# A change to a kernel

A Trainium2 kernel in raw Bass. Each change is traced through the code before it is run; then its result is given, and at the end why.

## The inputs

From the reference program:

~~~python
D_MODEL = 1024
BATCH = 1
SEQ = 512
DEPTH = 2
DEC_BATCH = 8
DEC_SEQ = 4
PAST_LEN = 1024
PAGE_SIZE = 128
N_ATTN_LAYERS = (DEPTH + 1) // 2
N_CONV_LAYERS = DEPTH // 2
A_WIDTH = D_MODEL // 2
HD_A = 64
H_A = A_WIDTH // (2 * HD_A)
DK_A = 2 * HD_A
DV_A = 2 * HD_A
B_WIDTH = D_MODEL - A_WIDTH
CONV_B_WIDTH = 31
C_WIDTH = D_MODEL
CONV_C_WIDTH = 3
IN_EVEN = 3 * A_WIDTH + 2 * B_WIDTH
N_GROUPS = 4
EXPERTS_PER_GROUP = 8
N_EXPERTS = N_GROUPS * EXPERTS_PER_GROUP
TOP_K_IN_GROUP = 2
F_EXPERT = 512
MOE_BLOCK = 128
Q_BLOCK = 128
ALIBI_MAX = 8.0
EPS = 1e-6
NEG_BIG = -1e30
kernel_name = 'hybrid_diffattn_conformer_shortconv_hmoe_step'
~~~

The reference program's inputs, by name, type and shape:

~~~text
x_prompt: float32 [1, 512, 1024]
x_sample: float32 [8, 4, 1024]
cache_k: float32 [1, 80, 128, 4, 128]
cache_v: float32 [1, 80, 128, 4, 128]
state_conv_b: float32 [1, 8, 30, 512]
state_conv_c: float32 [1, 8, 2, 1024]
page_table: int32 [8, 8]
c_prompt: float32 [1, 1024]
c_sample: float32 [8, 1024]
norm_mix_g: float32 [2, 1024]
norm_ffn_g: float32 [2, 1024]
w_ada: float32 [2, 1024, 6144]
b_ada: float32 [2, 6144]
w_in_a: float32 [1, 1024, 2560]
q_norm_g: float32 [1, 2, 64]
k_norm_g: float32 [1, 2, 64]
lam_q1: float32 [1, 64]
lam_k1: float32 [1, 64]
lam_q2: float32 [1, 64]
lam_k2: float32 [1, 64]
subln_g: float32 [1, 128]
convb_w: float32 [1, 31, 1, 512]
convb_b: float32 [1, 512]
convb_ln_g: float32 [1, 512]
convb_ln_b: float32 [1, 512]
w_out_a: float32 [1, 1024, 1024]
w_in_c: float32 [1, 1024, 3072]
convc_w: float32 [1, 3, 1, 1024]
w_out_c: float32 [1, 1024, 1024]
w_group: float32 [2, 1024, 4]
b_group: float32 [2, 4]
w_router: float32 [2, 1024, 32]
b_router: float32 [2, 32]
w_gate_up: float32 [2, 32, 1024, 1024]
w_down: float32 [2, 32, 512, 1024]
~~~

## The kernel

This version passes the check below. Parts that the changes do not touch are left out, as marked.

~~~python
from contextlib import ExitStack
import numpy as np
import concourse.bass as bass
from concourse import mybir
F32 = mybir.dt.float32
I32 = mybir.dt.int32
ALU = mybir.AluOpType
ACT = mybir.ActivationFunctionType
AX = mybir.AxisListType.X
P = 128
D = 1024
KD = D // P
TP, NSEQ, TS = 512, 8, 4
NS = NSEQ * TS
T = TP + NS
NT = TP // P + 1
LS = NT - 1
# ... lines 18 to 22 left out
E, G, EG = 32, 4, 8
# ... lines 24 to 34 left out
NR = E + G
MODS = 6
SLOT = 4096
NSLOT = 6
# ... lines 39 to 77 left out
    to = np.arange(64)
# ... lines 79 to 95 left out
W_G, W_YB, W_SC, W_GS = 0, 1024, 2048, 8192
W_RA, W_RB = 9760, 8448
assert W_RA + KD * NS <= W_N and W_RB + KD * NS <= W_G2 and R_EX + 6 * 48 <= W_BP and W_G2 + D <= W_RA
def hybrid_step(nc, a, o):
    with ExitStack() as ctx:
# ... lines 101 to 104 left out
        ring = sb("ring", [P, NSLOT, SLOT])
        X = sb("X", [P, NT, D])
        Hb = sb("Hb", [P, NT, D])
        hT = sb("hT", [P, KD, T])
        W = sb("W", [P, W_N])
        C = sb("C", [P, NC])
        modT = sb("modT", [P, 2 * MODS * KD, 9])
        scT = sb("scT", [P, 4, KD, 9])
        wr = sb("wr", [P, 2, KD, NR])
        rb = sb("rb", [P, 2, NR])
# ... lines 115 to 121 left out
        idx = sb("idx", [P, 2, NT], I32)
        wts = sb("wts", [P, 2, NT])
        late = sb("late", [P, 1])
        ps = ctx.enter_context(nc.psum_tensor("ps", [P, 8, 512], F32))
        x_dram = nc.dram_tensor("x_rows", (XR, D), F32).ap()
        ident, ones, upper = C[:, C_ID:C_ID + P], C[:, C_ONE:C_ONE + P], C[:, C_UP:C_UP + P]
# ... lines 128 to 140 left out
        def bank(b, *dims, rows=P, at=0):
            v = ps[0:rows, b, at:at + int(np.prod(dims))]
            if len(dims) == 1:
                return v
            n = "abcd"[:len(dims)]
            return v.rearrange(f"p ({' '.join(n)}) -> p {' '.join(n)}", **dict(zip(n, dims)))
        uT, uS = w(W_U, 4, PAD + TP), w(W_US, 4, NSEQ, PAD + TS)
        cv, V, raw, sg = w(W_CV, 4, T), w(W_V, NT, 512), w(W_RAW, 3, 512), w(W_SG, T)
        hflat = Hb[:, :, :].rearrange("p a b -> p (a b)")
        QT = hflat[:, 0:H * T].rearrange("p (h t) -> p h t", h=H)
        KT = hflat[:, H * T:2 * H * T].rearrange("p (h t) -> p h t", h=H)
        sq = hflat[:, 2 * H * T:2 * H * T + 512]
        zT = hflat[:, 0:KD * T].rearrange("p (c t) -> p c t", c=KD)
        vS, vK, vN = w(W_VS, KD, NSEQ, 2 + TS), w(W_VK, KD, 2), w(W_VN, KD, NS)
        xg, xT = w(W_XG, 2, D), w(W_XT, 2, KD, P)
        hh, hhT, yh = w(W_HH, 2, 256), w(W_HT, 2, 2, P), w(W_Y, 2, 512)
        xg2, xT2 = w(W_XG2, D, rows=XC), w(W_XT2, KD, XC)
# ... lines 158 to 163 stand in the diff
            if i < 2:
                return hflat[0:r, D * at:D * at + D]
            if i < LS:
                return W[0:r, D * (at - 4):D * (at - 4) + D]
            return tflat[0:r, D * (1 + k):D * (2 + k)]
        def store_rows(eng, at, y, done_sem, parts=2):
            r, n = P // parts, D // parts
            for z in range(parts):
                eng.dma_start(x_dram[at, n * z:n * z + n], y[r * z:r * z + r, :]).then_inc(done_sem, 16)
        SMP_U, SMP_QKV, SMP_WO, SMP_IN = 0, 2, (5, 13), 7
        smp_rows = (W[0:P, W_RB:W_RB + 512], W[0:P, W_RB + 512:W_RB + 1024], sq)
        smp_rows_wo = (W[0:P, W_GS + D:W_GS + D + 512], W[0:P, 3072:3584])
        smp_done = [W[0:P, at:at + 4 * 3 * NS].rearrange("p (q s t) -> p q s t", q=4, s=3) for at in (W_RB + 1024, W_RB)]
        def rows(i):
            return P if i < LS else NS
        def toks(i):
            return slice(P * i, P * i + rows(i))
        def mod(l, m):
            return modT[:, MODS * KD * l + KD * m:MODS * KD * l + KD * m + KD, :]
        slot_in = [sem(f"slot_in{s}") for s in range(NSLOT)]
        v_in = [sem(f"v_in{j}") for j in range(2)]
        phase_end = sem("phase_end")
        S = {n: sem(n) for n in (
            "params_in x_in page_in c_tr c_ev smp_mm smp_ok ada_mm row_ok row_tr prm_tr lam_sum lam_exp ada_ev "
# ... lines 188 to 192 left out
            "bch_mm cg_ok z_ok vs_in vs_tr vs_ok vo_tr vo_ok dve carried rows_set pad_set c_in misc_in route_in").split()}
        per_layer = dict(rms1_sum=NT, rms1_root=1, rms1_inv=1, rms2_sum=NT, rms2_root=NT, xn_a=2, xn_d=3, tr1=KD + 1,
                         ev1a=4, ev1d=5, gate_mm=1, gate_ev=4, wo_mm=2 * NT, wo_mul=2 * NT, wo_add=2 * NT, bc_mm=1,
                         bc_ev=8, rep_ok=4, h_ok=NT, disp=32 * NT, tr2=2 * LS + 1, ev2a=2 * LS + 1, lg_mm=1,
                         r_dif=1, r_exp=1, r_ok=1, cnt_mm=1, idx_ok=1, bounds=1, gate2_mm=1,
                         gate2_ev=4, y_w1=NT, y_add=NT)
        L = {n: sem(n) for n in per_layer}
        def layer_wait(eng, l, name, n):
            eng.wait_ge(L[name], per_layer[name] * l + n)
        M = {n: sem("m_" + n) for n in "xt_mm xa_ok xd_ok g0_mm gu_mm silu_ok h_ok ht_mm ht_ok down_mm y_ok".split()}
# ... lines 203 to 263 left out
        def _(sp):
            def load(s, src):
                sp.dma_start(ring[:, s, :].rearrange("p (k n) -> p k n", k=KD), src).then_inc(slot_in[s], 16)
# ... lines 267 to 273 left out
            for s, col in enumerate((3, 4, 0, 1, 2)):
                if s >= 2:
                    sp.wait_ge(S["ada_mm"], s - 1)
                load(s, wina[:, :, 512 * col:512 * col + 512])
            sp.wait_ge(S["ada_mm"], ADA0)
            ada_load(ADA0)
            wouta = a["w_out_a"][0].rearrange("(k p) n -> p k n", p=P)
            for l in range(2):
                for dst, src in ((rb[:, l, 0:G], a["b_group"][l:l + 1, :].to_broadcast([P, G])),
                                 (rb[:, l, G:NR], a["b_router"][l:l + 1, :].to_broadcast([P, E])),
                                 (wr[:, l, :, 0:G], a["w_group"][l].rearrange("(k p) n -> p k n", p=P)),
                                 (wr[:, l, :, G:NR], a["w_router"][l].rearrange("(k p) n -> p k n", p=P))):
                    sp.dma_start(dst, src).then_inc(S["route_in"], 16)
            sp.wait_ge(S["page_in"], 16)
            ck = a["cache_k"][0].rearrange("n r h d -> n r (h d)")
            cvd = a["cache_v"][0].rearrange("n r h d -> n r (h d)")
            def cache(s, n, src):
                for g in range(NPG):
                    page = sp.value_load(pgt[0:1, n * NPG + g:n * NPG + g + 1], min_val=0, max_val=a["cache_k"].shape[1] - 1)
                    sp.dma_start(ring[:, s, 512 * g:512 * g + 512], src[page, :, :]).then_inc(slot_in[s], 16)
            sp.wait_ge(S["u_mm"], 4)
            cache(0, 0, ck)
            cache(1, 1, ck)
            for n in range(ADA0 + 1, ADA):
                if n < ADA0 + 4:
                    sp.wait_ge(S["tok_mm"], NT * (n - ADA0))
                else:
                    sp.wait_ge(S["ada_mm"], n - 3)
                ada_load(n)
            sp.wait_ge(S["ada_mm"], ADA - 3)
            load(5, wouta[:, :, 0:512])
            sp.wait_ge(S["ada_mm"], ADA)
            load(4, wouta[:, :, 512:1024])
            for n in range(2, NSEQ):
                sp.wait_ge(S["sp_kt"], 8 * (n - 1))
                cache(n % 2, n, ck)
            for n in (6, 7):
                sp.wait_ge(S["sp_kt"], 8 * (n + 1))
                cache(n % 2, n, cvd)
            def experts(l):
                gu = a["w_gate_up"][l].rearrange("e (p k) n -> e p k n", p=P)
                dn = a["w_down"][l].rearrange("e (k p) n -> e p k n", p=P)
                def part(e, j, k):
                    src = gu[e, :, 4 * k:4 * k + 4, :] if k < 2 else dn[e, :, :, :]
# ... lines 318 to 329 stand in the diff
                def rows_in(p, j):
                    sp.wait_ge(M["xt_mm"], pdone(l, p - 2))
                    sp.dma_start(xg[:, j, :], x_dram[bass.ds(P * p, P), :]).then_inc(x_in[j], 16)
                def step(n, j, e, pair=None):
                    sp.wait_ge(M["g0_mm"], done(l, n))
                    part(e, j, 0)
                    sp.wait_ge(M["gu_mm"], done(l, n))
                    part(e, j, 1)
                    if pair is not None:
                        rows_in(*pair)
                    sp.wait_ge(M["down_mm"], done(l, n))
# ... lines 341 to 346 stand in the diff
                    step(4 * q + 1, 1, 3 * EG + q)
                    step(4 * q + 2, 0, q + 1, pair=(2 * q + 3, 1))
                    step(4 * q + 3, 1, EG + q + 1)
                    step(4 * q + 4, 0, 2 * EG + q + 1, pair=None if last else (2 * q + 4, 0))
                with sp.Fori(0, 6) as q:
# ... lines 352 to 354 left out
            def slots_done(l, n):
                for k, name in enumerate(("g0_mm", "gu_mm", "down_mm")):
                    sp.wait_ge(M[name], done(l, n))
# ... lines 358 to 360 left out
            for j in range(2):
                if j:
                    for i in range(NT):
                        sp.wait_ge(y_in[i], 32)
                for k in slots_done(0, E - 2 + j):
                    col = D * k + 512 * j
                    load(3 * j + k, winc[:, :, col:col + 512])
            woutc = a["w_out_c"][0].rearrange("(k p) n -> p k n", p=P)
            sp.wait_ge(S["bch_mm"], 4)
# ... lines 370 to 373 left out
        def _(pe):
            mm, tr = nc.tensor.matmul, nc.tensor.transpose
            def tile8(s):
                return ring[:, s, :].rearrange("p (k n) -> p k n", k=KD)
# ... lines 378 to 382 left out
            for c in range(KD):
                x = tr(ps[:, 7, 9 * c:9 * c + 9], W[0:9, W_C + P * c:W_C + P * c + P], ident[0:9, 0:9])
# ... lines 385 to 387 left out
            def ada_product(n, b):
                pe.wait_ge(slot_in[ada_slot(n)], ada_in(n))
# ... lines 390 to 399 left out
            for n in range(ADA0):
# ... lines 401 to 403 left out
                if n == 0:
# ... lines 405 to 407 left out
                    tr(ps[:, 6, 165:289], W[0:124, 2 * P:3 * P], ident[0:124, 0:124]).then_inc(S["prm_tr"], 1)
                    continue
# ... lines 410 to 415 left out
            def sample_strips(b, src, s):
                for k in range(KD):
                    z = 32 * (k % 4)
                    x = mm(ps[z:z + 32, b, :], src[:, k, TP:T], tile8(s)[:, k, :], start=(k < 4), stop=(k >= 4),
                           skip_group_check=True)
                x.then_inc(S["smp_mm"], 1)
            def strip_turn(to, rowbuf, m):
                return mm(to, rowbuf[:, P * m:P * m + P], C[:, C_SUM:C_SUM + NS], start=True, stop=True)
            def strip_sum(n, to, rowbuf):
                pe.wait_ge(S["smp_ok"], n + 1)
                return mm(to, C[:, C_SUM:C_SUM + NS], rowbuf, start=True, stop=True)
            def norm_transposes(l):
                layer_wait(pe, l, "xn_a", 2)
                layer_wait(pe, l, "xn_d", 3)
                for c in range(KD):
                    if c >= 4:
                        layer_wait(pe, l, "ev1a" if c % 2 == 0 else "ev1d", (c - 4) // 2 + 1)
                    for i in range(4):
                        x = tr(ps[:, c % 4, P * i:P * i + P], Hb[:, i, P * c:P * c + P], ident)
                    x.then_inc(L["tr1"], 1)
                for c in range(KD):
                    x = tr(ps[:, 4, NS * c:NS * c + NS], Hb[0:NS, LS, P * c:P * c + P], ident[0:NS, 0:NS])
# ... lines 438 to 440 left out
            def spread(l, n, src, b0, at=W_RA):
                for c in range(KD):
                    mm(ps[:, b0 + c // 4, P * (c % 4):P * (c % 4) + P], src[:, c, 0:1].to_broadcast([P, P]), ident,
                       start=True, stop=True)
                layer_wait(pe, l, "rep_ok", n)
                for c in range(KD):
                    x = mm(ps[0:NS, b0 + 2 + c // 4, P * (c % 4):P * (c % 4) + P], w(at, KD, NS)[:, c, :], ident,
                           start=True, stop=True)
                return x
            def h_spreads(l):
# ... lines 451 to 472 stand in the diff
            for m in range(4):
                if m >= 2:
                    pe.wait_ge(S["u_ok"], 2 * (m - 1))
                for s in range(2):
                    if m == 0:
                        sample_strips(6 + s, hT, s)
                    ws = tile8(s)[:, :, P * m:P * m + P]
                    for k in range(KD):
                        x = mm(ps[:, 2 * (m % 2) + s, :], ws[:, k, :], hT[:, k, 0:TP], start=(k == 0), stop=(k == KD - 1))
                if m == 0:
                    pe.wait_ge(S["smp_ok"], SMP_U + 2)
# ... lines 484 to 488 left out
            for r in range(2):
                for c in range(4):
                    x = tr(ps[:, 6 + r, 120 * c:120 * c + 120], w(W_RAW + 512 * r, 4, P, rows=120)[:, c, :],
                           ident[0:120, 0:120])
# ... lines 493 to 495 left out
            for u in range(3 * NT):
                s, i = 2 + u // NT, u % NT
                if i == 0:
                    pe.wait_ge(slot_in[s], 32)
                if i == LS - 1:
                    sample_strips(5, hT, s)
                if u >= 4:
                    pe.wait_ge(S["tok_copy"], u - 3)
                if i == LS:
                    x = strip_sum(SMP_QKV + u // NT, ps[0:NS, u % 4, :], sg[:, 0:512] if u < 2 * NT else raw[:, 2, :])
                else:
                    for k in range(KD):
                        x = mm(ps[:, u % 4, :], hT[:, k, toks(i)], tile8(s)[:, k, :], start=(k == 0), stop=(k == KD - 1))
# ... lines 509 to 552 left out
            def norm_sums(h):
                pe.wait_ge(S["on_sq"], h + 1)
                mm(ps[:, 6, :], ones, sq, start=True, stop=True).then_inc(S["on_mm"], 1)
# ... lines 556 to 587 left out
            def key_turns(n, q):
                c = 8 * n + q
                if q == 0:
                    pe.wait_ge(slot_in[n % 2], seq * (n // 2) + seq + 16)
# ... lines 592 to 627 left out
            def weights(g):
# ... lines 629 to 635 left out
                mm(ps[0:NS, 2, 64:128], w(W_S, PAST + NS)[:, PAST:PAST + NS], cm, start=True, stop=True).then_inc(
                    S["sp_pt"], 1)
            def values(i):
# ... lines 639 to 642 left out
                else:
                    pe.wait_ge(slot_in[n % 2], 5 * seq + 16)
# ... lines 645 to 655 left out
            def gather(i):
# ... lines 657 to 662 left out
                for h in range(H):
                    x = mm(ps[:, 3, TS * h:TS * h + TS],
# ... lines 665 to 698 left out
            mm(ps[:, 4, 0:H * NS], ones, sq[:, 0:H * NS], start=True, stop=True).then_inc(S["on_mm"], 1)
            pe.wait_ge(S["on_root"], H + 1)
            h_spreads(0)
            layer_wait(pe, 0, "bc_ev", 4)
            spread(0, 3, mod(0, 2), 0).then_inc(L["gate_mm"], 1)
            meet(pe, 5)
            layer_wait(pe, 0, "gate_ev", 4)
# ... lines 706 to 736 stand in the diff
                    L["cnt_mm"], 1)
                spread(l, 4, mod(l, 5), 0).then_inc(L["gate2_mm"], 1)
                meet(pe, k0)
                def gate_up(xt, j, half, signal):
                    for k in range(4 * half, 4 * half + 4):
                        at = ring[:, 3 * j + half, D * (k % 4):D * (k % 4) + D].rearrange("p (g f) -> p g f", g=2)
                        for z in range(2):
                            x = mm(ps[CAP * z:CAP * z + CAP, 2 + j, :], xt[:, k, :], at[:, :, 256 * z:256 * z + 256],
                                   start=(k == 0), stop=(k == KD - 1))
                    x.then_inc(signal, 1)
                def h_turns(src, j, signal):
                    for k in range(2):
                        x = tr(ps[:, 4 + 3 * j, P * k:P * k + P], src[:, P * k:P * k + P], ident)
                    x.then_inc(signal, 1)
                def down(ht, j, signal):
                    for k in range(FE // P):
                        for z in range(2):
                            at = D * k + 512 * z
                            x = mm(ps[CAP * z:CAP * z + CAP, 5 + j, :], ht[:, k % 2, CAP * (k // 2):CAP * (k // 2) + CAP],
                                   ring[:, 3 * j + 2, at:at + 512], start=(k == 0), stop=(k == FE // P - 1))
                    x.then_inc(signal, 1)
                def pair_turns(lane, count, p):
# ... lines 759 to 762 left out
                    for k in range(KD):
                        x = tr(ps[:, k // 4, P * (k % 4):P * (k % 4) + P], xg[:, lane, k:D:KD], ident)
                    x.then_inc(M["xt_mm"], 1)
                def landed(j, k, p):
                    pe.wait_ge(slot_in[3 * j + k], p * 16 + (base_in[l][3 * j + k] + 16))
                def step(n, j, p, lane, nxt=None):
                    def one_pass(c):
# ... lines 770 to 772 left out
                        for k in range(KD):
                            x = tr(ps[:, 0, XC * k:XC * k + XC], xg2[:, k:D:KD], ident[0:XC, 0:XC])
                        x.then_inc(F["products"], 1)
                        pe.wait_ge(F["dve"], c * 4 - 3)
                        pe.wait_ge(M["h_ok"], done(l, n - 2))
# ... lines 778 to 788 left out
                        tr(ps[:, 4 + 3 * j, 0:P], hh2, ident).then_inc(F["products"], 1)
# ... lines 790 to 801 left out
                    pe.wait_ge(M["h_ok"], done(l, n - 2))
# ... lines 803 to 811 left out
                    pe.wait_ge(M["h_ok"], done(l, n))
# ... lines 813 to 847 left out
            for c in range(KD):
                if c >= 2:
                    pe.wait_ge(S["z_ok"], c - 1)
                for s in range(3):
                    r = 3 * (c // 4) + s
                    if c % 4 == 0:
                        pe.wait_ge(slot_in[r], in0[r] + 16 * PAIRS + 16)
                        if s:
                            pe.wait_ge(S["smp_ok"], SMP_IN + r)
# ... lines 857 to 860 left out
                if c % 4 == 0:
                    pe.wait_ge(S["smp_ok"], SMP_IN + 3 * (c // 4) + 3)
# ... lines 863 to 878 left out
        def _(act):
            fn = nc.scalar.activation
            def copy(out, src, **k):
                return fn(out, src, ACT.Copy, **k)
# ... lines 883 to 893 left out
            act.dma_start(X[0:NS, LS, :], a["x_sample"].rearrange("s t d -> (s t) d")).then_inc(S["x_in"], 16)
# ... lines 895 to 904 left out
            fn(W[0:9, W_C:W_C + D], W[0:9, W_C:W_C + D], ACT.Silu).then_inc(S["c_ev"], 1)
            act.wait_ge(S["c_tr"], 1)
            copy(cT[:, :, 0:9], bank(7, KD, 9)).then_inc(S["c_ev"], 1)
# ... lines 908 to 913 left out
            def ada_row(n, b, at):
                act.wait_ge(S["ada_mm"], n + 1)
                copy(w(at, 512), ps[:, b, :]).then_inc(S["row_ok"], 1)
# ... lines 917 to 922 left out
            def rms(l, r):
# ... lines 924 to 927 left out
                root(st[:, 8:8 + NT], st[:, 0:NT], D).then_inc(L[f"rms{r}_root"], 1)
            def h_rows(l):
                layer_wait(act, l, "bc_mm", 1)
                for n, at in enumerate((W_AP, W_AS, W_BP, W_BS)):
                    r = NS if n % 2 else P
                    for z in range(2):
                        copy(w(at + 512 * z, 512, rows=r), ps[0:r, 2 * n + z, :]).then_inc(L["bc_ev"], 1)
            def norm(l):
# ... lines 936 to 941 left out
                for i in range(2):
                    fn(Hb[:, i, :], X[:, i, :], ACT.Copy, scale=st[:, 16 + i:17 + i]).then_inc(L["xn_a"], 1)
# ... lines 944 to 948 left out
            def sample_row(n, b, to):
                act.wait_ge(S["smp_mm"], n + 1)
                copy(to, ps[:, b, :]).then_inc(S["smp_ok"], 1)
            def gates(l, name, to=w(W_G, D), to_s=w(W_GS, D, rows=NS), b=4):
                layer_wait(act, l, name + "_mm", 1)
                for z in range(2):
                    copy(to[:, 512 * z:512 * z + 512], ps[:, b + z, :]).then_inc(L[name + "_ev"], 1)
                    copy(to_s[:, 512 * z:512 * z + 512], ps[0:NS, b + 2 + z, :]).then_inc(L[name + "_ev"], 1)
# ... lines 957 to 963 left out
            act.dma_start(x_dram.rearrange("(n p) d -> p n d", p=P), X[:, 0:1, :].to_broadcast([P, XR // P, D])).then_inc(
# ... lines 965 to 968 left out
            for m in range(4):
# ... lines 970 to 973 left out
                fn(sg[:, TP:T], ps[:, 4, 64 * m + NS:64 * m + 2 * NS], ACT.Sigmoid).then_inc(S["u_sig"], 1)
# ... lines 975 to 979 left out
            for u in range(3 * NT):
# ... lines 981 to 990 left out
                if u >= 2 * NT:
                    copy(V[0:r, i, :], ps[0:r, u % 4, :]).then_inc(S["tok_copy"], 1)
# ... lines 993 to 999 left out
                copy(raw[0:r, u % 3, :], ps[0:r, u % 4, :]).then_inc(S["tok_copy"], 1)
# ... lines 1001 to 1012 left out
            copy(so[0:PAD, 0:512], ps[0:PAD, 6, :]).then_inc(S["uo_ev"], 1)
            copy(so[0:NS, 512:1024], ps[0:NS, 4, :]).then_inc(S["uo_ev"], 1)
            ada_row(4, 7, W_AR)
            for c in range(4):
# ... lines 1017 to 1019 left out
                fn(w(W_RAW, 2, T)[:, c % 2, :], cv[:, c, :], ACT.Square).then_inc(S["ln_sq"], 1)
            act.wait_ge(S["ln_mm"], 5)
            root(sg[:, 0:TP], ps[:, 2, :], 512).then_inc(S["ln_root"], 1)
            root(sg[:, TP:T], ps[:, 3, 0:NS], 512).then_inc(S["ln_root"], 1)
# ... lines 1024 to 1049 left out
            for u in range(4 * H):
# ... lines 1051 to 1057 left out
                copy(w(W_PT, 4, TP)[:, 0:i + 1, P * i:P * i + P], bank(4 + u % 2, i + 1, P)).then_inc(S["at_pt"], 1)
                if i == 3:
# ... lines 1060 to 1062 left out
                    copy(hT[:, h, 0:TP], ps[:, 6, :]).then_inc(S["at_ov"], 1)
                    act.wait_ge(S["at_ov"], h + 1)
                    fn(sq, hT[:, h, 0:TP], ACT.Square).then_inc(S["on_sq"], 1)
# ... lines 1066 to 1072 left out
            def keys(n, qs):
                for q in qs:
# ... lines 1075 to 1077 left out
                    copy(w(W_KT, 2 * H, 512)[:, q, :], ps[:, 4, :]).then_inc(S["sp_eva"], 1)
# ... lines 1079 to 1081 left out
            def weights(g):
# ... lines 1083 to 1085 left out
                copy(w(W_PS, 64 * NPG), ps[:, 3, :]).then_inc(S["sp_ptev"], 1)
                copy(w(W_PS + 64 * NPG, 64, rows=NS), ps[0:NS, 2, 64:128]).then_inc(S["sp_ptev"], 1)
            def values(i):
# ... lines 1089 to 1091 left out
                copy(w(W_OS, 2, 512)[:, i % 2, :], ps[:, 6 + i % 2, :]).then_inc(S["sp_oev"], 1)
# ... lines 1093 to 1106 left out
            meet(act, 4)
            fn(sq[:, 0:H * NS].rearrange("p (h t) -> p h t", h=H), hT[:, 0:H, TP:T], ACT.Square).then_inc(S["on_sq"], 1)
            act.wait_ge(S["on_mm"], H + 1)
            root(w(W_RN, H * NS), ps[:, 4, 0:H * NS], 2 * HD).then_inc(S["on_root"], 1)
            h_rows(0)
# ... lines 1112 to 1131 stand in the diff
                gates(l, "gate2", w(W_G2, D), tflat[0:NS, 0:D], 0)
                meet(act, k0)
                def flat(x):
                    return x.rearrange("p a b -> p (a b)")
                def pair_turned(lane, count, p):
# ... lines 1137 to 1139 left out
                    copy(flat(xT[:, lane, 0:4, :]), ps[:, 0, :]).then_inc(M["xa_ok"], 1)
                def step(n, j, p, lane, nxt=None):
# ... lines 1142 to 1159 left out
                    copy(yh[:, j, :], ps[:, 5 + j, :]).then_inc(M["y_ok"], 1)
# ... lines 1161 to 1170 left out
            def norm_tile(j):
                i, r = in_turn[j], rows(in_turn[j])
                layer_wait(act, 0, "y_add", j + 1)
                fn(Hb[0:r, i, :], X[0:r, i, :], ACT.Square, accum_out=st[0:r, i:i + 1]).then_inc(L["rms1_sum"], 1)
                layer_wait(act, 1, "rms1_sum", j + 1)
                root(st[0:r, 8 + i:9 + i], st[0:r, i:i + 1], D).then_inc(L["rms1_root"], 1)
# ... lines 1177 to 1185 left out
            act.dma_start(w(W_ST, D, rows=16), a["state_conv_c"][0].rearrange("s t c -> (s t) c")).then_inc(S["vs_in"], 16)
# ... lines 1187 to 1190 left out
            for c in range(KD):
# ... lines 1192 to 1198 left out
                copy(g[:, 0:TP], ps[:, 4 * (c % 2) + 1, :]).then_inc(S["cg_ok"], 1)
                if c % 4 == 0:
                    copy(smp_done[c // 4], bank(7 if c < 4 else 3, 4, 3, NS)).then_inc(S["cg_ok"], 1)
            meet(act, 7)
            act.wait_ge(S["vo_tr"], 1)
            for z in range(2):
                copy(tflat[0:2, 512 * z:512 * z + 512], ps[0:2, z, :]).then_inc(S["vo_ok"], 1)
                copy(tflat[0:NS, D + 512 * z:D + 512 * z + 512], ps[0:NS, 2 + z, :]).then_inc(S["vo_ok"], 1)
            act.wait_ge(S["vo_ok"], 4)
            act.dma_start(o["conv_c_prompt"][0, 0], tflat[0:2, 0:D]).then_inc(S["out_dma"], 16)
            for s in range(NSEQ):
                act.dma_start(o["conv_c_sample"][0, s], tflat[TS * s + 2:TS * s + 4, D:2 * D]).then_inc(S["out_dma"], 16)
# ... lines 1211 to 1221 left out
        def _(dve):
# ... lines 1223 to 1241 left out
            def ada_mod(n, b):
                dve.wait_ge(S["row_tr"], n + 1)
                tt(modT[:, 4 * n:4 * n + 4, :], bank(b, 4, 9), b3(bT[:, 4 * n:4 * n + 4], 9), ALU.add).then_inc(S["ada_ev"], 1)
# ... lines 1245 to 1301 left out
            for r in range(2):
                v.tensor_copy(uS[:, :, 4 * r:4 * r + 4, 0:PAD], bank(6 + r, 4, 4, PAD)).then_inc(S["st_ev"], 1)
# ... lines 1304 to 1353 left out
            def norm_scale(h):
# ... lines 1355 to 1357 left out
                stt(out=hT[:, h, 0:TP], in0=hT[:, h, 0:TP], scalar=subg, in1=r, op0=ALU.mult, op1=ALU.mult).then_inc(
# ... lines 1359 to 1421 left out
            def gather(i):
                n = order_v[i]
                dve.wait_ge(S["sp_ot"], i + 1)
                v.tensor_copy(hT[:, 0:H, TP + TS * n:TP + TS * n + TS], bank(3, H, TS)).then_inc(
# ... lines 1426 to 1438 left out
            for i in range(3, NSEQ):
                gather(i)
            meet(dve, 4)
            def repeat(src, at=W_RA):
                v.tensor_copy(w(at, KD, NSEQ, TS), b3(src[:, :, 1:9], TS)).then_inc(L["rep_ok"], 1)
# ... lines 1444 to 1454 stand in the diff
                tt(hv, hv, w(W_BP if i < LS else W_BS, D, rows=r), ALU.add).then_inc(L["h_ok"], 1)
            h_repeats(0)
            dve.wait_ge(S["on_root"], H + 1)
            rn = w(W_RN, H, NS)
            link(v.reciprocal(rn, rn))
            stt(out=hT[:, 0:H, TP:T], in0=hT[:, 0:H, TP:T], scalar=subg, in1=rn, op0=ALU.mult, op1=ALU.mult).then_inc(
                S["on_ok"], 1)
            layer_wait(dve, 0, "bc_mm", 1)
            repeat(mod(0, 2))
# ... lines 1464 to 1482 stand in the diff
                hot, mh = w(R_HOT, 2, NT, E), w(R_MH, 2, NT, E)
                cum = w(R_CUM, NT + 1, E)
                ex, pa, pb = (w(R_EX + 48 * n, 48) for n in range(3))
                bef, far = (w(R_EX + 144 + 32 * n, E) for n in range(2))
                i32, i32m, grpm = (C[:, x:x + E].unsqueeze(1).to_broadcast([P, NT, E]) for x in (C_I32, C_I32M, C_GRPM))
# ... lines 1488 to 1493 left out
                layer_wait(dve, l, "lg_mm", 1)
                dve.wait_ge(S["route_in"], 128)
                link(tt(lg[:, 0:LS, :], bank(5, LS, NR), rb[:, l:l + 1, :].to_broadcast([P, LS, NR]), ALU.add))
                link(tt(lg[0:NS, LS, :], ps[0:NS, 5, NR * LS:NR * NT], rb[0:NS, l, :], ALU.add))
# ... lines 1498 to 1506 left out
                link(tt(me, lg[:, :, G:NR], t1, ALU.add))
                for q, (src, top) in enumerate(((me, v1), (m2, v2))):
# ... lines 1509 to 1540 left out
                v.tensor_copy(idx[:, :, :].rearrange("p k i -> p (k i)"), st[:, 24:24 + 2 * NT]).then_inc(L["idx_ok"], 1)
# ... lines 1542 to 1558 left out
                def step(n, j, p, lane, nxt=None):
# ... lines 1560 to 1574 left out
                    tt(hh[:, j, :], hh[:, j, :], ps[:, 2 + j, 256:512], ALU.mult).then_inc(M["h_ok"], 1)
# ... lines 1576 to 1590 left out
            def norm_tile(j):
# ... lines 1592 to 1594 left out
                ts(Hb[0:r, i, :], X[0:r, i, :], st[0:r, 16 + i:17 + i], None, ALU.mult).then_inc(L["xn_d"], 1)
# ... lines 1596 to 1614 left out
            v.tensor_copy(vS[:, :, :, 0:2], bank(7, KD, NSEQ, 2)).then_inc(S["vs_ok"], 1)
            dve.wait_ge(S["vs_ok"], 1)
            y3s = y3[:, TP:T].rearrange("p (s t) -> p s t", t=TS)
            for c in range(KD):
# ... lines 1619 to 1634 left out
                tt(zT[:, c, TP:T], y3[:, TP:T], smp_done[c // 4][:, c % 4, 0, :], ALU.mult).then_inc(S["z_ok"], 1)
# ... lines 1636 to 1642 left out
        def _(pool):
            g = nc.gpsimd
            meet(pool, 0)
            for u in range(2 * NT):
# ... lines 1647 to 1652 left out
                if u >= NT:
# ... lines 1654 to 1656 left out
                    dst = (o["k_prompt"][0, 0, toks(i)].rearrange("t h d -> t (h d)") if i < LS
                           else o["k_sample"][0].rearrange("s t h d -> (s t) (h d)"))
                    pool.dma_start(dst, raw[0:r, u % 3, :]).then_inc(S["kv_out"], 16)
            for i in range(NT):
                pool.wait_ge(S["tok_copy"], 2 * NT + i + 1)
                dst = (o["v_prompt"][0, 0, toks(i)].rearrange("t h d -> t (h d)") if i < LS
# ... lines 1663 to 1667 left out
            def cache(n):
                for k in range(NPG):
                    page = pool.value_load(pgt[0:1, n * NPG + k:n * NPG + k + 1], min_val=0,
                                           max_val=a["cache_v"].shape[1] - 1)
                    pool.dma_start(ring[:, 2 + n % 2, 512 * k:512 * k + 512], cvp[page, :, :]).then_inc(v_in[n % 2], 16)
# ... lines 1673 to 1675 left out
            cache(0)
            cache(1)
            for n in range(2, 6):
                pool.wait_ge(S["sp_ov"], n - 1)
                cache(n)
# ... lines 1681 to 1688 stand in the diff
                        L["wo_add"], 1)
            pool.wait_ge(S["rows_set"], 16)
            out_add(0)
            def ffn(l, k0):
                layer_wait(pool, l, "h_ok", NT)
                layer_wait(pool, l, "idx_ok", 1)
# ... lines 1695 to 1701 stand in the diff
                meet(pool, k0)
                def step(n, j, p, lane, nxt=None):
                    def one_pass(c):
                        pool.wait_ge(F["products"], c * 4 - 3)
                        carry(pool)
# ... lines 1707 to 1715 left out
                for i in in_turn:
                    for k in range(2):
                        g.indirect_dma_start(out=y_pair(i, k), out_offset=None, in_=x_dram,
                                             in_offset=bass.IndirectOffsetOnAxis(ap=idx[0:rows(i), k, i:i + 1], axis=0),
# ... lines 1720 to 1728 left out
_OUTS = [("y_prompt", (1, TP, D)), ("y_sample", (NSEQ, TS, D)), ("k_prompt", (1, 1, TP, H, P)),
         ("v_prompt", (1, 1, TP, H, P)), ("k_sample", (1, NSEQ, TS, H, P)), ("v_sample", (1, NSEQ, TS, H, P)),
         ("conv_b_prompt", (1, 1, PAD, 512)), ("conv_b_sample", (1, NSEQ, PAD, 512)),
         ("conv_c_prompt", (1, 1, 2, D)), ("conv_c_sample", (1, NSEQ, 2, D))]
# ... lines 1733 to 1738 left out
    given.update(consts=constants(), prompt_bias=prompt_bias(), sample_bias=sample_bias(), slot_numbers=slot_numbers())
# ... lines 1740 to 1747 left out
~~~

## The check

Each version is built for the chip and then run in the instruction-level simulator with its race detector on. The run must end, and the outputs must be finite and agree with the reference within bounds. A version can fail by a data race, a semaphore race, a deadlock, NaN or inf, wrong values, a read of memory that it has not written, or a refusal by the build. The simulator fills memory that was never written with NaN and refuses most reads of bytes that still belong to an earlier tile. The race detector takes semaphore waits and drains, with what follows from them, as order. Queue order serves between TensorE's matmuls and transposes, except in the row-tile case below; on another engine it does not order a compute instruction's write after an earlier compute instruction's read, whatever the distance. It also counts as data races, when nothing orders them, two engines on one PSUM bank and 32-partition quadrant, reads included; two matmuls from different row tiles of one tiling mode into one bank and quadrant; and two Pool instructions in which different Q7 cores both read or both write the same 16 partitions, the cores being counted from each operand's start partition. A wait on an engine's compute instruction covers its earlier compute instructions. Most reads of SBUF or PSUM bytes last written under another tensor's name are refused, padding included.

## Change 1, to the kernel above

~~~diff
--- before.py
+++ after.py
@@ -158,6 +158,14 @@
         hh2, hhT2, yh2 = w(W_HH2, P), w(W_HT2, 4, XC), w(W_Y2, 256)
         tflat = hT[:, :, :].rearrange("p c t -> p (c t)")
         in_turn = (LS,) + tuple(range(LS))
+        out_units = ((0, 0), (1, 0), (0, 1), (1, 1), (0, 2), (1, 2), (0, 3), (0, LS), (1, LS), (1, 3))
+        norm_turn = (0, 1, 2, LS, 3)
+        def whole(i):
+            return out_units.index((1, i)) + 1
+        def h_row(l, i):
+            if l and i < LS:
+                return ring[:, 4, D * i:D * i + D]
+            return Hb[0:P if i < LS else NS, i, :]
         def y_pair(i, k):
             at = 2 * i + k
             r = P if i < LS else NS
@@ -318,12 +326,14 @@
                     sp.dma_start(ring[:, 3 * j + k, :].rearrange("p (k n) -> p k n", k=4), src).then_inc(
                         slot_in[3 * j + k], 16)
                 for s in range(NSLOT):
+                    if l and s == 4:
+                        continue
                     if l == 0 and s < 4:
                         sp.wait_ge(S["sp_ov"], (6, 7, 5, 8)[s])
                     elif l == 0:
-                        layer_wait(sp, 0, "wo_mm", NT if s == 5 else 2 * NT)
+                        layer_wait(sp, 0, "wo_mm", 7 if s == 5 else 2 * NT)
                     elif s < 2:
-                        layer_wait(sp, 1, "wo_mm", NT * (s + 1))
+                        layer_wait(sp, 1, "wo_mm", (7, 2 * NT)[s])
                     else:
                         sp.wait_ge(S["bch_mm"], 4 * (s // 3 + 1))
                     part(EG * (s // 3), s // 3, s % 3)
@@ -341,6 +351,8 @@
                     part(e, j, 2)
                 layer_wait(sp, l, "disp", 32 * NT)
                 rows_in(0, 0)
+                if l:
+                    part(EG, 1, 1)
                 rows_in(1, 1)
                 step(0, 0, 2 * EG, pair=(2, 0))
                 def quad(q, last=False):
@@ -451,22 +463,70 @@
                 spread(l, 1, scT[:, 2 + l, :, :], 0)
                 spread(l, 2, mod(l, 3), 4, W_RB).then_inc(L["bc_mm"], 1)
             def out_proj(l, yT, slots, arrived):
-                for n, s in enumerate(slots):
-                    pe.wait_ge(slot_in[s], arrived[n])
-                    for i in range(NT):
-                        u = n * NT + i
-                        if i == LS - 1:
-                            layer_wait(pe, l, "gate_ev", 4)
-                            sample_strips(4 + n, yT, s)
-                        if u >= 4:
-                            layer_wait(pe, l, "wo_mul", u - 3)
-                        if i == LS:
-                            strip_sum(SMP_WO[l] + n, ps[0:NS, u % 4, :], smp_rows_wo[n]).then_inc(L["wo_mm"], 1)
-                            continue
+                def unit(u):
+                    n, i = out_units[u]
+                    if u < 2:
+                        pe.wait_ge(slot_in[slots[n]], arrived[n])
+                    if u >= 4:
+                        layer_wait(pe, l, "wo_mul", u - 3)
+                    if i == LS:
+                        x = strip_sum(SMP_WO[l] + n, ps[0:NS, u % 4, :], smp_rows_wo[n])
+                    else:
                         for k in range(KD):
-                            x = mm(ps[0:rows(i), u % 4, :], yT[:, k, toks(i)], tile8(s)[:, k, :],
+                            x = mm(ps[:, u % 4, :], yT[:, k, toks(i)], tile8(slots[n])[:, k, :],
                                    start=(k == 0), stop=(k == KD - 1))
-                        x.then_inc(L["wo_mm"], 1)
+                    x.then_inc(L["wo_mm"], 1)
+                def strips(n):
+                    layer_wait(pe, l, "gate_ev", 4)
+                    if n:
+                        pe.wait_ge(S["smp_ok"], SMP_WO[l] + n)
+                    sample_strips(4, yT, slots[n])
+                def h_turns(j):
+                    i = norm_turn[j]
+                    layer_wait(pe, l, "h_ok", j + 1)
+                    if i == LS:
+                        for c in range(KD):
+                            x = tr(ps[:, 4, NS * c:NS * c + NS], h_row(l, LS)[:, P * c:P * c + P], ident[0:NS, 0:NS])
+                        x.then_inc(L["tr2"], 1)
+                        return
+                    layer_wait(pe, l, "gate_ev", 4)
+                    if j:
+                        layer_wait(pe, l, "ev2a", 2 * min(j, 3) + (j > 3))
+                    for c in range(KD):
+                        x = tr(ps[:, 6 + c // 4, P * (c % 4):P * (c % 4) + P], h_row(l, i)[:, P * c:P * c + P], ident)
+                        if c % 4 == 3:
+                            x.then_inc(L["tr2"], 1)
+                def logits(j):
+                    i = norm_turn[j]
+                    layer_wait(pe, l, "ev2a", (2, 4, 6, 7, 9)[j])
+                    for k in range(KD):
+                        x = mm(ps[0:rows(i), 5, NR * i:NR * i + NR], hT[:, k, toks(i)], wr[:, l, k, :],
+                               start=(k == 0), stop=(k == KD - 1))
+                    if j == NT - 1:
+                        x.then_inc(L["lg_mm"], 1)
+                for u in range(3):
+                    unit(u)
+                h_turns(0)
+                unit(3)
+                strips(0)
+                if l == 0:
+                    pe.wait_ge(S["route_in"], 128)
+                logits(0)
+                unit(4)
+                h_turns(1)
+                unit(5)
+                strips(1)
+                logits(1)
+                unit(6)
+                h_turns(2)
+                unit(7)
+                unit(8)
+                unit(9)
+                logits(2)
+                h_turns(3)
+                logits(3)
+                h_turns(4)
+                logits(4)
             norm_transposes(0)
             pe.wait_ge(slot_in[0], 16)
             pe.wait_ge(slot_in[1], 16)
@@ -706,31 +766,6 @@
             out_proj(0, hT, (5, 4), (in0[5], in0[4]))
             def ffn(l, k0):
                 layer_wait(pe, l, "wo_mul", 2 * NT)
-                def logits(i):
-                    layer_wait(pe, l, "ev2a", min(2 * i + 2, 2 * LS + 1))
-                    for k in range(KD):
-                        x = mm(ps[0:rows(i), 5, NR * i:NR * i + NR], hT[:, k, toks(i)], wr[:, l, k, :],
-                               start=(k == 0), stop=(k == KD - 1))
-                    if i == LS:
-                        x.then_inc(L["lg_mm"], 1)
-                if l == 0:
-                    pe.wait_ge(S["route_in"], 128)
-                for i in range(LS):
-                    layer_wait(pe, l, "h_ok", i + 1)
-                    if i >= 2:
-                        layer_wait(pe, l, "ev2a", 2 * i - 2)
-                    for c in range(KD):
-                        x = tr(ps[:, 2 * (i % 2) + c // 4, P * (c % 4):P * (c % 4) + P], Hb[:, i, P * c:P * c + P], ident)
-                        if c % 4 == 3:
-                            x.then_inc(L["tr2"], 1)
-                    if i >= 1:
-                        logits(i - 1)
-                layer_wait(pe, l, "h_ok", NT)
-                for c in range(KD):
-                    x = tr(ps[:, 4, NS * c:NS * c + NS], Hb[0:NS, LS, P * c:P * c + P], ident[0:NS, 0:NS])
-                x.then_inc(L["tr2"], 1)
-                logits(LS - 1)
-                logits(LS)
                 layer_wait(pe, l, "r_ok", 1)
                 mm(ps[:, 6, 0:E * NT + E], ones, w(R_CUM, E * NT + E), start=True, stop=False, skip_group_check=True)
                 mm(ps[:, 6, 0:E * NT], upper, w(R_CC, E * NT), start=False, stop=True, skip_group_check=True).then_inc(
@@ -1112,20 +1147,33 @@
             gates(0, "gate", b=0)
             meet(act, 5)
             def ffn(l, k0):
-                for n in range(2):
-                    sample_row(SMP_WO[l] + n, 4 + n, smp_rows_wo[n])
-                for i in range(NT):
-                    r = rows(i)
-                    layer_wait(act, l, "wo_add", NT + i + 1)
+                def x_root(j):
+                    i, r = norm_turn[j], rows(norm_turn[j])
+                    layer_wait(act, l, "wo_add", whole(i))
                     fn(w(W_SC, D, rows=r), X[0:r, i, :], ACT.Square, accum_out=st[0:r, i:i + 1]).then_inc(L["rms2_sum"], 1)
-                    layer_wait(act, l, "rms2_sum", i + 1)
+                    layer_wait(act, l, "rms2_sum", j + 1)
                     root(st[0:r, 8 + i:9 + i], st[0:r, i:i + 1], D).then_inc(L["rms2_root"], 1)
-                for i in range(LS):
+                def h_turned(j):
+                    i = norm_turn[j]
+                    if i == LS:
+                        layer_wait(act, l, "tr2", 7)
+                        copy(hT[:, :, TP:T], bank(4, KD, NS)).then_inc(L["ev2a"], 1)
+                        return
                     for z in range(2):
-                        layer_wait(act, l, "tr2", 2 * i + z + 1)
-                        copy(hT[:, 4 * z:4 * z + 4, toks(i)], bank(2 * (i % 2) + z, 4, P)).then_inc(L["ev2a"], 1)
-                layer_wait(act, l, "tr2", 2 * LS + 1)
-                copy(hT[:, :, TP:T], bank(4, KD, NS)).then_inc(L["ev2a"], 1)
+                        layer_wait(act, l, "tr2", 2 * min(j, 3) + (j > 3) + z + 1)
+                        copy(hT[:, 4 * z:4 * z + 4, toks(i)], bank(6 + z, 4, P)).then_inc(L["ev2a"], 1)
+                x_root(0)
+                h_turned(0)
+                sample_row(SMP_WO[l], 4, smp_rows_wo[0])
+                x_root(1)
+                h_turned(1)
+                sample_row(SMP_WO[l] + 1, 4, smp_rows_wo[1])
+                x_root(2)
+                h_turned(2)
+                x_root(3)
+                x_root(4)
+                h_turned(3)
+                h_turned(4)
                 layer_wait(act, l, "r_dif", 1)
                 fn(st[:, 56:76], st[:, 56:76], ACT.Exp)
                 fn(st[:, 76:81], st[:, 76:81], ACT.Exp).then_inc(L["r_exp"], 1)
@@ -1444,11 +1492,11 @@
             def h_repeats(l):
                 repeat(scT[:, 2 + l, :, :])
                 repeat(mod(l, 3), W_RB)
-            def h_tile(l, i):
-                r = rows(i)
-                layer_wait(dve, l, "rms2_root", i + 1)
+            def h_tile(l, j):
+                i, r = norm_turn[j], rows(norm_turn[j])
+                layer_wait(dve, l, "rms2_root", j + 1)
                 link(v.reciprocal(st[0:r, 16 + i:17 + i], st[0:r, 8 + i:9 + i]))
-                hv = Hb[0:r, i, :]
+                hv = h_row(l, i)
                 x = stt(out=hv, in0=X[0:r, i, :], scalar=st[0:r, 16 + i:17 + i], in1=w(W_AP if i < LS else W_AS, D, rows=r),
                         op0=ALU.mult, op1=ALU.mult)
                 link(x)
@@ -1464,19 +1512,19 @@
             meet(dve, 5)
             def out_mul(l):
                 layer_wait(dve, l, "gate_ev", 4)
-                for u in range(2 * NT):
-                    z, i = divmod(u, NT)
+                for u, (z, i) in enumerate(out_units):
                     layer_wait(dve, l, "wo_mm", u + 1)
                     if u >= 2:
                         layer_wait(dve, l, "wo_add", u - 1)
                     tt(w(W_YB, 2, 512, rows=rows(i))[:, u % 2, :], ps[0:rows(i), u % 4, :],
                        w((W_G if i < LS else W_GS) + 512 * z, 512, rows=rows(i)), ALU.mult).then_inc(L["wo_mul"], 1)
-                    if l == 0 and u > NT:
-                        h_tile(l, u - NT - 1)
+                    if z and i < LS - 1:
+                        h_tile(l, i)
+                    if u == (9 if l else 8):
+                        h_tile(l, 3)
+                h_tile(l, 4)
             out_mul(0)
             def ffn(l, k0):
-                for i in range(LS if l == 0 else 0, NT):
-                    h_tile(l, i)
                 repeat(mod(l, 5))
                 lg = w(R_LG, NT, NR)
                 me, cc, t1, m2, pr = (w(x, NT, E) for x in (R_ME, R_CC, R_T, R_M2, R_PR))
@@ -1681,8 +1729,7 @@
             meet(pool, 4)
             meet(pool, 5)
             def out_add(l):
-                for u in range(2 * NT):
-                    z, i = divmod(u, NT)
+                for u, (z, i) in enumerate(out_units):
                     layer_wait(pool, l, "wo_mul", u + 1)
                     xv = X[0:rows(i), i, 512 * z:512 * z + 512]
                     g.tensor_tensor(xv, xv, w(W_YB, 2, 512, rows=rows(i))[:, u % 2, :], ALU.add).then_inc(
@@ -1695,7 +1742,7 @@
                 for i in range(NT):
                     for k in range(2):
                         g.indirect_dma_start(out=x_dram, out_offset=bass.IndirectOffsetOnAxis(
-                            ap=idx[0:rows(i), k, i:i + 1], axis=0), in_=Hb[0:rows(i), i, :], in_offset=None,
+                            ap=idx[0:rows(i), k, i:i + 1], axis=0), in_=h_row(l, i), in_offset=None,
                             bounds_check=XR - 1, oob_is_err=False).then_inc(L["disp"], 16)
                 layer_wait(pool, l, "disp", 32 * NT)
                 layer_wait(pool, l, "bounds", 1)
~~~

### Trace

1. The hunks, in the diff's order.
- Helpers: `out_units`, `norm_turn = (0,1,2,4,3)`, `whole`, and `h_row`, which puts layer 1's prompt rows in ring slot 4.
- SP `experts`: slot 4 is skipped in layer 1, and the `wo_mm` thresholds become 7 and 10.
- SP: `part(EG, 1, 1)` is issued after the `disp` wait.
- PE `out_proj`: ten units on banks 0-3, strips on bank 4 only, turns on banks 6, 7 and 4, logits on bank 5.
- PE `ffn`: the old turns and logits are removed.
- ACT `ffn`: `x_root`, `h_turned` and `sample_row` are interleaved.
- DVE: `h_tile` is indexed by turn and called inside `out_mul`; the calls in `ffn` are removed.
- Pool: `out_add` follows the new order, and dispatch reads `h_row`.

2. Unit numbers. u0..u9 are (0,0),(1,0),(0,1),(1,1),(0,2),(1,2),(0,3),(0,4),(1,4),(1,3). `whole` gives 2, 4, 6 for tiles 0, 1, 2, then 9 for LS and 10 for tile 3. `x_root(j)` therefore waits for `wo_add` 2, 4, 6, 9, 10, each after both halves of that X row are added.

3. First trips: is there a cycle?
- PE issues u0, u1, u2, then `h_turns(0)` waits `h_ok` 1.
- DVE multiplies u0 and u1, Pool adds both, and `wo_add` reaches 2.
- ACT's first call `x_root(0)` runs, and DVE `h_tile(l,0)` gets `rms2_root` 1. `h_ok` is 1 and the turns run.
- ACT `h_turned(0)` takes `tr2` 1 and 2, giving `ev2a` 2.
- PE issues u3 and `strips(0)`. ACT `sample_row` follows, and `logits(0)` needs `ev2a` 2, already due. No cycle.

4. Middle trips.
- u4 needs `wo_mul` 1. `h_turns(1)` needs `h_ok` 2, hence DVE u3, `wo_add` 4 and ACT `x_root(1)`, which stands behind a `sample_row` whose strips are already issued.
- u5 needs `wo_mul` 2. `strips(1)` waits `smp_ok` at `SMP_WO[l] + 1`, which is 6 in layer 0; `sample_row(5,...)` makes it 6.
- `logits(1)` needs `ev2a` 4, and u6 needs `wo_mul` 3. `h_turns(2)` needs `h_ok` 3, from DVE u5, `wo_add` 6 and `x_root(2)`, behind the second `sample_row`, whose strips precede it. It closes.

5. Last trips.
- u7, u8 and u9 wait `wo_mul` 4, 5 and 6. The strip sums in u7 and u8 wait `smp_ok` 6 and 7 in layer 0.
- Layer 0: DVE calls `h_tile(0,3)` after u8. `x_root(3)` needs `wo_add` 9, which follows the ninth multiply, already issued. Then u9 and `h_tile(0,4)` run.
- Layer 1 does both after u9. Pool needs only `wo_mul` 10.
- ACT reaches `x_root(3)` after `h_turned(2)`, which needs `tr2` 6, issued before u7. No cycle.

6. Turn counts. `tr2` goes 2, 4, 6, 7, 9. ACT waits 7 for LS and 2*3+1+z+1 = 8, 9 for tile 3. `ev2a` goes 2, 4, 6, 7, 9, and the tuple in `logits` is `(2, 4, 6, 7, 9)`. The per-layer totals stay 2*LS+1 = 9. `h_ok` gets five per layer and `smp_ok` keeps its numbering.

7. PSUM: can two engines meet in one bank?
- Banks 0-3: unit u waits for the multiply of u-4.
- Banks 6 and 7: `h_turns(j)` waits for the previous prompt tile's `ev2a`; j=4 waits 7, which covers ACT's earlier copies at 6. The first waits `gate_ev` 4, so ACT's reads by `h_rows` and `gates` are past.
- Bank 4: `strips(1)` waits for `sample_row` 0. `h_turns(3)` follows u8, whose `strip_sum` waited for the second sample row. ACT copies the LS turns only after `tr2` 7.
- Bank 5 has only PE until `lg_mm`. The groups run one after another, so a later `start` clears only bits of finished sums, as the Trainium skill says of `first_mm` in its PSUM page.
- `cnt_mm` on bank 6 follows `logits(4)`, which waited `ev2a` 9.
Row tiles: the strips and logits contract all 128 rows. The LS turns contract 32 rows from partition 0 in another tiling mode. No pair of different row tiles in one mode meets.

8. Layer 0 reads yT = hT while `h_turned` writes hT. Is an unread column overwritten? Tile 0 is read by u0 and u1, before `h_turns(0)`; tile 1 by u2 and u3; tile 2 by u4 and u5; tile 3 by u6 and u9, before `h_turns(4)`. TP:T is read only by the two strips, before `h_turns(3)`. Each ACT write waits a `tr2` from a later PE instruction, and that covers the earlier matmuls. Closed.

9. Layer 1, with zT at `hflat[:, 0:4352]`. Prompt rows go to the ring, but LS goes to `Hb[0:NS, LS]`, at 4096..5119. That overlaps zT chunk 7 (3808..4351), columns 288..543. Is it written before u9 reads tile 3? The line `if u == (9 if l else 8)` puts this write after DVE's wait for `wo_mm` 10, so every zT read is done. Layer 0 has no zT, and its `sq` in that row was last read before `on_root`.

10. Ring slot 4 in layer 1.
- It held winc columns for the second half. DVE's first write there follows `wo_mm` of layer 1, later on PE than all bch matmuls. The output weights use other slots, as the load thresholds for slots 0 and 1 show.
- The old early reload is skipped by `if l and s == 4: continue`.
- The new `part(EG, 1, 1)` equals part(8,1,1), the same content. It stands after `disp` 32*NT, so the scatters have read the rows. PE's turns precede `lg_mm`, then `idx_ok`, then Pool's scatters. All users are ordered.
- It remains slot 4's first expert load, so the slot's increments keep their order and base. PE's wait for it cannot block SP's way to it.

11. SP thresholds. Slot 5 (layer 0) and slot 0 (layer 1) hold n=0, read directly by u0, u2, u4, u6 and `strips(0)`. `wo_mm` 7 is u6, and u7 reads only a row buffer. The other slot waits 10, and u9 is its last reader. Correct.

12. W buffers. `W_SC` 2048..3071 lies between `W_YB` and the row buffer at 3072. The other row buffer, 9216..9727, lies past W_GS+D and below W_RA. YB parity is guarded by `wo_add` u-1. Router writes start only after `h_tile(l,4)`, hence after `rms2_root` 5 and `wo_add` 10.

13. In layer 1, do the h rows exist before `out_proj` needs them? The call order there is left out. `spread` takes rep numbers 1 and 2 for the h rows and 3 for the gate, and the old `out_proj` already waited `gate_ev` midway. So the h spreads precede `out_proj`.

14. ACT sends `tflat[0:2, 0:D]` and the sample rows out by DMA from hT, and `h_turned(0)` now writes hT sooner. The wait for those DMAs is left out. The old `ffn` showed none either, so it stands before `ffn` on ACT or in some other unprinted line. In the first case the new order is covered; the printed lines show no fault.

15. Operands and Pool. `h_row` views are two-dimensional, of 128 or 32 rows, and legal for TensorE, VectorE and the scatter. Pool adds start at partition 0 in every operand, so each core keeps its own partitions. `route_in` 128 is waited before `logits(0)`. DVE waits `rms2_root`, so its X read follows both Pool adds.

16. Weighing. No certain fault was met. The riskiest access is layer 1's LS row over the zT tail, closed by `if u == (9 if l else 8)`. Next is slot 4, closed by the `disp` wait ahead of `part(EG, 1, 1)`. The remaining doubt is the unprinted wait for the conv_c output DMAs. The forecast is a pass.

Verdict before the run: it passes the check (chance of passing: 87 in 100).

### Result

The version passed the check. It also gave the right result on a Trainium2 chip.

## Why change 1 passed

A near version failed with a data race:

~~~text
RaceCondition: Single-core race (core 0)
READ(ring) without proper synchronization with prior op WRITE(ring) that updates slot_in0 to 960, but this READ only waited on slot_in0 >= 944. The prior op is SDMA packets on HWDGE queue of SP (qSPDynamicHW) engines 0,1,2,3,4,5,6,7,8,9,10,11,12,13,14,15 (#239 on engine 0).
Prior Instruction I-1445 :  SP DMACopy wait:S[wo_mm]>=15 out=[dt.float32@ring_set:[[24576, 128], [1, 4096]]] in=[dt.float32@in_w_gate_up_dram_set+33554432:[[8192, 128], [1, 4096]]] queue=qSPDynamicHW mode=Copy oob_is_err=True cce_op=AluOpType.bypass single_packet=False ant_dge_precooked=True  update:S[slot_in0]+=16
[cut]
~~~

From that version to this one:

~~~diff
--- before.py
+++ after.py
@@ -332,7 +332,7 @@
                         sp.wait_ge(S["sp_ov"], (6, 7, 5, 8)[s])
                     elif l == 0:
-                        layer_wait(sp, 0, "wo_mm", NT if s == 5 else 2 * NT)
+                        layer_wait(sp, 0, "wo_mm", 7 if s == 5 else 2 * NT)
                     elif s < 2:
-                        layer_wait(sp, 1, "wo_mm", NT * (s + 1))
+                        layer_wait(sp, 1, "wo_mm", (7, 2 * NT)[s])
                     else:
                         sp.wait_ge(S["bch_mm"], 4 * (s // 3 + 1))
~~~

The tightest place is slot 0 in layer 1. SP reloads it with expert weights while `out_proj` still multiplies by the output weights it holds. Under `out_units`, the n=0 half is read directly by u0, u2, u4, u6 and `strips(0)`. Its last direct reader is u6, unit (0,3), the seventh. `(7, 2 * NT)[s]` makes SP wait for `wo_mm` 10 + 7 = 17, which u6 raises.

The near version kept `NT * (s + 1)`, hence 10 + 5 = 15, reached at u4, unit (0,2). The message shows `S[wo_mm]>=15` on I-1445. That instruction writes slot 0 from `in_w_gate_up` at offset 33554432, which is 32 × 1024 × 1024: layer 1, expert 0. A read of `ring` that waited only for 944 was not ordered against it. The reader is cut off; likely it is u6. Before the change, five units meant that all n=0 units were done, so 15 was enough.

The same edit for layer 0's slot 5 prevents nothing by itself, since SP has already waited for `wo_mm` 10 at s = 4 in the same loop.

The deciding rule comes from the code and the message: a reload must wait for the slot's last reader in the new order.

The trace in hindsight. The forecast was right. Step 11 decided it: it names u0, u2, u4, u6 and `strips(0)` as readers and u6 as the seventh unit, exactly the line in which the near version raced. Steps 10 and 13 rest partly on the left-out layer 1 call of `out_proj`, and step 14 on a left-out wait for the output DMAs. The simulator pass settles these doubts for the checker. On the chip only the right result of that run is known.

To carry over. When a change reorders units that signal one shared counter, recompute each reload threshold as the position of that buffer's last reader in the new order, including the per-layer base.
